# A change to a kernel

A Trainium2 kernel in raw Bass. Each change is traced through the code before it is run; then its result is given, and at the end why.

## The inputs

From the reference program:

~~~python
D_MODEL = 1024
BATCH = 1
SEQ = 512
DEPTH = 2
N_MIXERS = 3
EXPAND = 2
D_INNER = EXPAND * D_MODEL
GLA_HEADS = 4
GLA_DK = D_MODEL // GLA_HEADS
GLA_DV = D_INNER // GLA_HEADS
GLA_RANK = 16
GLA_GATE_NORM = 16.0
GLA_CHUNK = 64
DSA_HEADS = 16
DSA_HEAD_DIM = D_INNER // DSA_HEADS
IDX_HEADS = 8
IDX_DIM = 64
TOPK_MAX = 256
Q_BLOCK = 128
ATTN_SCALE = DSA_HEAD_DIM ** -0.5
INDEX_SCALE = (IDX_HEADS ** -0.5) * (IDX_DIM ** -0.5)
CONV_WIDTH = 31
ROPE_THETA = 500000.0
DSA_ROT_DIM = DSA_HEAD_DIM // 4
IDX_ROT_DIM = IDX_DIM // 4
PLE_DIM = 256
ALPHA = (2 * DEPTH) ** 0.25
BETA = (8 * DEPTH) ** -0.25
NORM_EPS = 1e-5
GLA_IN = 2 * GLA_HEADS * GLA_DK + 2 * D_INNER + GLA_RANK
DSA_IN = 2 * D_INNER + 2 * DSA_HEAD_DIM + IDX_HEADS * IDX_DIM + IDX_DIM + IDX_HEADS
CONV_IN = 3 * D_INNER
DEPTH_2 = 1
N_GROUPS = 5
HEAD_DIM = 64
GROUP_HEADS = 4
GROUP_W = GROUP_HEADS * HEAD_DIM
MIX_W = N_GROUPS * GROUP_W
N_MEM = 256
CHUNK = 128
CONV_K = 4
RWKV_DECAY_RANK = 16
EPS = 1e-6
def setup_inputs(seed=0):
    out = dict(first_inputs(seed))
    for name, value in second_inputs(seed + 1).items():
        if name != "x":
            out[name + "_2"] = value
    return out
def setup_inputs(seed=0):
    import zlib
    import numpy as np
    out = dict(_drawn_inputs(seed))
    spreads = {}
    factors = {'gla_b_a': 5.111,
     'gla_gn_g': 8.0,
     'sgu_norm_g_2': 24.543,
     'sgu_b_2': 11.357,
     'fox_q_g_2': 8.0,
     'fox_k_g_2': 8.0,
     'mlstm_conv_b_2': 24.234,
     'mlstm_i_b_2': 64.0,
     'mlstm_f_b_2': 39.76,
     'rwkv_w2_2': 7.352,
     'rwkv_a0_2': 6.832,
     'rwkv_k_k_2': 200.0,
     'rwkv_k_a_2': 3.127,
     'rwkv_ln_g_2': 9.198,
     'mem_norm_g_2': 8.0,
     'mem_q_g_2': 8.0,
     'mem_k_g_2': 8.0,
     'mlstm_out_g_2': 6.084}
    for name, (base, spread) in spreads.items():
        noise = np.random.default_rng([zlib.crc32(name.encode()), seed]).standard_normal(out[name].shape)
        drawn = base * np.exp(spread * noise) if base else spread * noise
        out[name] = jnp.asarray(drawn.astype(out[name].dtype))
    for name, factor in factors.items():
        out[name] = (out[name] * factor).astype(out[name].dtype)
    return out
~~~

## The kernel

This version passes the check below. Parts that the changes do not touch are left out, as marked.

~~~python
from contextlib import ExitStack
import numpy as np
import concourse.bass as bass
from concourse import mybir
from concourse.alu_op_type import AluOpType as ALU
F32 = mybir.dt.float32
F32R = mybir.dt.float32r
I32 = mybir.dt.int32
U32 = mybir.dt.uint32
ACT = mybir.ActivationFunctionType
AX = mybir.AxisListType.X
P = 128
# ... lines 13 to 15 left out
KD = D // P
DI = 2048
KI = DI // P
# ... lines 19 to 32 left out
        self.past = {}
# ... lines 34 to 59 left out
class Program:
# ... lines 61 to 63 left out
        self.sem = Semaphores(nc, self.ctx)
# ... lines 65 to 76 left out
        self.w_high_made, self.w_low_made = (self.ctx.enter_context(self.nc.semaphore(n)) for n in ("w_high_made", "w_low_made"))
# ... lines 78 to 97 left out
    def add_rows(self, w, tiles, a, b):
        sources, at = [], 0
        for first, last in tiles:
# ... lines 101 to 143 left out
    def split_low(self, pool, upto=None, parts=1, halved=None):
        while self.lows < self.highs and (upto is None or self.splits[self.lows] < upto):
            i, n = self.lows, self.splits[self.lows]
            _, k, cols, _, _ = self.chunks[n]
            pool.wait_ge(self.w_high_made, i + 1)
            low, whole, high = (self.slot(w, m % RING, k, cols) for w, m in ((self.w_low, i), (self.w_ring, n), (self.w_high, i)))
            steps = 2 if n == halved else parts
            for a in range(steps):
                if a and n == halved:
                    ins.then_inc(self.sem["half_low"], self.sem.add("half_low", 1))
                part = slice(a * k // steps, (a + 1) * k // steps)
                ins = self.nc.gpsimd.tensor_tensor(low[:, part], whole[:, part], high[:, part].bitcast(F32), ALU.subtract)
            ins.then_inc(self.w_low_made, 1)
            self.lows += 1
    def chunk(self, pe, n, half_low=None):
        _, k, cols, split, landed = self.chunks[n]
        if half_low is not None:
            pe.wait_ge(*half_low)
            return [self.slot(w, split % RING, k, cols) for w in (self.w_high, self.w_low)]
        if split is None:
            pe.wait_ge(self.w_landed[n % RING], landed)
            return self.slot(self.w_ring, n % RING, k, cols)
        pe.wait_ge(self.w_low_made, split + 1)
        return [self.slot(w, split % RING, k, cols) for w in (self.w_high, self.w_low)]
# ... lines 168 to 176 left out
    sem, past, add = g.sem, g.sem.past, g.sem.add
# ... lines 178 to 187 left out
    sem, past, add = g.sem, g.sem.past, g.sem.add
# ... lines 189 to 193 left out
    sem, past, add = g.sem, g.sem.past, g.sem.add
# ... lines 195 to 204 left out
def split_feature_major_pe(g, pe, before, src, nk, nt, banks, ks=None):
    sem, past, add = g.sem, g.sem.past, g.sem.add
# ... lines 207 to 213 left out
def split_feature_major_act(g, act, before, dst, nk, banks, scale=None, ks=None):
    sem, past, add = g.sem, g.sem.past, g.sem.add
# ... lines 216 to 219 left out
def split_feature_major_dve(g, dve, before, dst, nk, banks, scale=None, ks=None):
    sem, past, add = g.sem, g.sem.past, g.sem.add
# ... lines 222 to 226 left out
def phase_load(g):
    nc, t, ps = g.nc, g.t, g.ps
    NFQ = HALF + IDX_HALF
    sem, past, count, add = g.sem, g.sem.past, g.sem.count, g.sem.add
# ... lines 231 to 234 left out
    with ExitStack() as stack:
# ... lines 236 to 243 left out
        both = g.sb(stack, "both", [P, 2, NT, NFQ])
# ... lines 245 to 248 left out
        if block:
# ... lines 250 to 353 left out
            def _(pool):
# ... lines 355 to 369 left out
                g.split_low(pool)
# ... lines 371 to 396 left out
    g.sem.end_phase(barrier=False)
def phase_gla(g, mix_a, mix_b, gT, first):
    nc, t = g.nc, g.t
    sem, past, count, add = g.sem, g.sem.past, g.sem.count, g.sem.add
# ... lines 401 to 404 left out
    with ExitStack() as stack:
# ... lines 406 to 429 left out
        ps = g.ps
# ... lines 431 to 448 left out
        if block:
            @block.tensor
            def _(pe):
# ... lines 452 to 465 left out
                for c in range(4):
                    for half in range(HALVES):
                        opening = c == 0 and half == 0
                        if opening:
                            pe.wait_ge(*g.first_low)
                            w = [g.slot(part, 0, KD, CHUNK) for part in (g.w_high, g.w_low)]
                        else:
                            w = g.chunk(pe, c_v + HALVES * c + half)
                        done = "v_ready" if half == HALVES - 1 else "v_half"
                        for j in range(NT):
# ... lines 476 to 478 left out
                            if opening:
# ... lines 480 to 482 left out
                            for k in range(KD):
                                if opening and j == 0 and k == KD // 2:
# ... lines 485 to 489 left out
                        if opening:
# ... lines 491 to 528 left out
                for n in range(2 * NF):
                    if n % 2 == 0:
                        w = g.chunk(pe, c_q + n // 2)
# ... lines 532 to 545 left out
                for c in range(4):
                    for half in range(HALVES):
                        w = g.chunk(pe, c_z + HALVES * c + half)
                        done = "z_ready" if half == HALVES - 1 else "z_half"
                        for j in range(NT):
# ... lines 551 to 557 left out
                            if c and half == 1:
# ... lines 559 to 561 left out
                                split_feature_major_pe(g, pe, 0, v_tok, KI, NT, [0, 1, 2, 3], [4 * (c - 1) + j])
# ... lines 563 to 565 left out
                def last_turns(pe):
                    pe.wait_ge(*gated)
                    for k in range(KI - 4, KI):
                        for j in range(NT):
                            ins = nc.tensor.transpose(ps[:, 4 + k % 4, j * P:(j + 1) * P], v_tok[:, j, k * P:(k + 1) * P], g.ident[:])
                        ins.then_inc(turned_whole, 1)
                g.last_turns = last_turns
                g.gT_made = sem["turned_low"], past["turned_low"]
            @block.scalar
            def _(act):
# ... lines 576 to 647 left out
                for n in range(16):
# ... lines 649 to 654 left out
                    if n >= 4:
                        split_feature_major_act(g, act, 0, gT, KI, [0, 1, 2, 3], scale=g.col("gla_gn_g"), ks=[n - 4])
                    if n % 4 == 3:
                        g.split_high(act, c_z + n // 2 + 3)
                split_feature_major_act(g, act, 0, gT, KI, [4, 5, 6, 7], scale=g.col("gla_gn_g"), ks=range(KI - 4, KI))
            @block.vector
            def _(dve):
# ... lines 662 to 738 left out
                for n in range(16):
# ... lines 740 to 745 left out
                    if n >= 4:
                        split_feature_major_dve(g, dve, 0, gT, KI, [0, 1, 2, 3], scale=g.col("gla_gn_g"), ks=[n - 4])
                split_feature_major_dve(g, dve, 0, gT, KI, [4, 5, 6, 7], scale=g.col("gla_gn_g"), ks=range(KI - 4, KI))
            @block.gpsimd
            def _(pool):
                g.split_low(pool)
# ... lines 752 to 755 left out
    g.sem.end_phase(barrier=False)
def turn_token_tile_pe(g, pe, seen, src, j, banks):
    sem, past, add = g.sem, g.sem.past, g.sem.add
    for half, bank in enumerate(banks):
# ... lines 760 to 764 left out
    sem, past, add = g.sem, g.sem.past, g.sem.add
    for half, bank in enumerate(banks):
# ... lines 767 to 770 left out
    sem, past, add = g.sem, g.sem.past, g.sem.add
    for half, bank in enumerate(banks):
        dve.wait_ge(sem["turned_high"], past["turned_high"] + seen + half + 1)
        at = slice(half * KD // 2, (half + 1) * KD // 2), slice(j * P, (j + 1) * P)
        g.nc.vector.tensor_tensor(dst[1][:, at[0], at[1]], g.ps[:, bank, :].rearrange("p (k t) -> p k t", t=P), dst[0][:, at[0], at[1]].bitcast(F32),
                                  ALU.subtract).then_inc(sem["turned_low"], add("turned_low", 1))
def phase_post(g, layer, gT, first, then_norm, gT_at):
    nc, t = g.nc, g.t
    sem, past, count, add = g.sem, g.sem.past, g.sem.count, g.sem.add
    NH = D // COLS
    KP = 2
    HALVES = COLS // CHUNK
    LAST = NH * HALVES - 1
    ps = g.ps
    end = first + 2 * D // CHUNK + D // CHUNK
    gates = first + 2 * NH * HALVES
    x_from = t["x"][0].rearrange("(j p) d -> p j d", p=P) if layer == 0 else g.x_dram
    normed_banks = lambda j: (2 * (j % 2), 2 * (j % 2) + 1)
    final_banks = lambda j: (j, NT + j)
    with ExitStack() as stack:
        x = r = g.sb(stack, f"x{layer}", [P, NT, D])
        scaled = g.alias(f"x_scaled{layer}", [P, NT, D], F32, gT_at)
        early_ple = [(0, 0), (0, 1), (0, 2), (0, 3), (1, 0), (1, 1)]
        ple_bank = lambda u: NT + 1 + u // 2
        ple = g.alias(f"ple{layer}", [P, len(early_ple), COLS], F32, gT_at + 4 * NT * D)
        w_ple = g.sb(stack, f"w_ple{layer}", [P, KP, D])
        gain = g.sb(stack, f"gain{layer}", [P, D])
        shift = g.sb(stack, f"shift{layer}", [P, D])
        p_tok = g.sb(stack, f"p_tok{layer}", [P, NT, KP * P])
        next_gain = p_tok[:].rearrange("p j a -> p (j a)")
        pT = g.sb(stack, f"pT{layer}", [P, KP, T])
        gate = g.sb(stack, f"gate{layer}", [P, 2, COLS])
        stats = g.sb(stack, f"stats{layer}", [P, NT, NH, 6])
        moments = g.sb(stack, f"moments{layer}", [P, NT, 2])
        rstd = g.sb(stack, f"rstd_x{layer}", [P, NT])
        sumsq = g.sb(stack, f"sumsq_x{layer}", [P, NH, NT])
        block = g.block
        gT_made, gT_count = g.gT_made
        gT_done = gT_made, gT_count + KI
        last_turns = g.last_turns
        if block:
            @block.tensor
            def _(pe):
                def part(w, n, c, j):
                    cols = slice((n % HALVES) * CHUNK, (n % HALVES + 1) * CHUNK)
                    for k in range(KD):
# ... lines 817 to 834 stand in the diff
                        to_feature_major_pe(g, pe, (0, 0), p_tok, KP, NT, [6, 7])
                def normed(j):
                    if j == 0:
                        pe.wait_ge(sem["y_added"], past["y_added"] + NT)
                    elif j >= 2:
                        pe.wait_ge(sem["turned_low"], past["turned_low"] + 2 * (j - 1))
                    pe.wait_ge(sem["normed"], past["normed"] + j + 1)
                    turn_token_tile_pe(g, pe, 2 * j, r, j, normed_banks(j))
                wa = g.chunk(pe, first + 2 * LAST)
                for j in range(NT - 1):
                    part(wa, LAST, 0, j)
                wb = g.chunk(pe, first + 2 * LAST + 1)
                part(wb, LAST, 1, 0).then_inc(sem["y_last"], add("y_last", 1))
                part(wb, LAST, 1, 1).then_inc(sem["y_last"], add("y_last", 1))
                part(wa, LAST, 0, NT - 1).then_inc(sem["y_last_half"], add("y_last_half", 1))
                g.release("y_last_half")
                part(wb, LAST, 1, 2).then_inc(sem["y_last"], add("y_last", 1))
                normed(0)
                part(wb, LAST, 1, 3).then_inc(sem["y_last"], add("y_last", 1))
                g.release("y_last")
                normed(1)
                pe.wait_ge(sem["w_ple_landed"], past["w_ple_landed"] + 16)
                def embed(bank, n, j):
                    for k in range(KP):
                        ins = g.product(ps[:, bank, :], pT[:, k, j * P:(j + 1) * P], w_ple[:, k, n * COLS:(n + 1) * COLS], k == 0, k == KP - 1)
                    return ins
                def embed_early(u):
                    if u % 2 == 0:
                        pe.wait_ge(sem["y_added"], past["y_added"] + NT + ple_bank(u) - NT + 1)
                    else:
                        pe.wait_ge(sem["ple_copied"], past["ple_copied"] + u)
                    embed(ple_bank(u), *early_ple[u]).then_inc(sem["ple_early"], add("ple_early", 1))
                embed_early(0)
                turned_whole, turned_low = sem["turned_whole"], (sem["turned_low"], past["turned_low"] + 2 * NT)
                x_made = (sem["x_scaled"], past["x_scaled"]) if then_norm else (sem["x_added"], past["x_added"] + (NH - 1) * NT)
                add("turned_whole", 2 * NT)
                def final(pe, j):
                    pe.wait_ge(x_made[0], x_made[1] + j + 1)
                    for half, bank in enumerate(final_banks(j)):
                        for k in range(KD // 2):
                            at = (half * KD // 2 + k) * P
                            ins = nc.tensor.transpose(ps[:, bank, k * P:(k + 1) * P], (scaled if then_norm else x)[:, j, at:at + P], g.ident[:])
                        ins.then_inc(turned_whole, 1)
# ... lines 878 to 880 left out
                for n in range(NH):
                    for half in range(HALVES):
                        first_chunk = n == 0 and half == 0
                        w = g.chunk(pe, gates + HALVES * n + half, (sem["half_low"], past["half_low"] + 1) if first_chunk else None)
                        done = "gate_ready" if half == HALVES - 1 else "gate_half"
                        for j in range(NT):
# ... lines 887 to 895 left out
                            for k in range(KD):
                                if first_chunk and j == 0 and k == KD // 2:
                                    w = g.chunk(pe, gates)
# ... lines 899 to 1082 left out
            def _(pool):
                g.split_low(pool, gates + 1, halved=gates)
                pool.wait_ge(sem["normed"], past["normed"] + NT)
                g.split_low(pool)
# ... lines 1087 to 1098 left out
    g.sem.end_phase(barrier=False)
# ... lines 1100 to 1111 left out
def phase_dsa(g, qT, zT, gT, first):
    nc, t, ps = g.nc, g.t, g.ps
    sem, past, count, add = g.sem, g.sem.past, g.sem.count, g.sem.add
    IT = IDX_HEADS * IDX_DIM // P
    with ExitStack() as stack:
# ... lines 1117 to 1158 left out
        if block:
            @block.tensor
            def _(pe):
                w = g.chunk(pe, c_kv)
# ... lines 1163 to 1174 left out
                for i in range(IT):
                    if i % PER == 0:
                        w = g.chunk(pe, c_qi + i // PER)
# ... lines 1178 to 1182 left out
                w = g.chunk(pe, c_ki)
# ... lines 1184 to 1187 left out
                chunk = [None]
                def project(n, ks=range(KD)):
                    if n == 0 and 0 in ks:
                        chunk[0] = g.chunk(pe, c_heads, (sem["half_low"], past["half_low"] + 1))
                    elif n == 0:
                        chunk[0] = g.chunk(pe, c_heads)
                    elif n % PER == 0 and 0 in ks:
                        chunk[0] = g.chunk(pe, c_heads + n // PER)
                    w = chunk[0]
# ... lines 1197 to 1477 left out
            def _(pool):
# ... lines 1479 to 1494 left out
                def project(n):
                    if n % PER == PER - 1:
                        g.split_low(pool, c_heads + n // PER + 1 + RING)
                def turn_query(h):
                    turn(qT[0:R, h, :], R, "q_rotated")
                g.split_low(pool, c_heads + RING, halved=c_heads)
# ... lines 1501 to 1510 left out
                g.split_low(pool)
# ... lines 1512 to 1514 left out
    g.gT_made = sem["head_low"], past["head_low"]
    g.last_turns = lambda pe: None
    g.sem.end_phase(barrier=False)
# ... lines 1518 to 1535 left out
SECOND_CHUNKS = {"uA": [(A0, A0 + GW)], "vA": [(A0 + GW, A0 + 2 * GW)],
# ... lines 1537 to 1539 left out
                 "zA": [(A0 + 2 * GW, B0)], "zB": [(B0 + 3 * GW + GH, C0)],
# ... lines 1541 to 1544 left out
def phase_project(g, s, first):
    nc, t, ps = g.nc, g.t, g.ps
    sem, past, count, add = g.sem, g.sem.past, g.sem.count, g.sem.add
    w2 = {name: i for i, name in enumerate(SECOND_CHUNKS)}
    c_in = first
    end = first + len(w2)
    tiles = []
    def tok(c, col, width, engine, what):
        tiles.extend((w2[c], col, width, j, engine, what) for j in range(NT))
    def fm(c, col, n, engine, what, width=P):
        tiles.extend((w2[c], col + i * width, width, None, engine, (what, i)) for i in range(n))
# ... lines 1556 to 1560 left out
    fm("zA", 0, 2, "act", "zA")
    tiles.insert(-1, (w2["zA"], 0, 0, None, "dve", ("gates_turned", 0)))
# ... lines 1563 to 1572 left out
    for i, tile in enumerate(tiles):
        nth.append(sum(x[4] == tile[4] for x in tiles[:i + 1]))
    NB = 6
    with ExitStack() as stack:
        per = D // T
        mem = s.mixT[:, 2:2 + MT * per, :].rearrange("p (j k) n -> p j (k n)", j=MT)
        memT = s.memT
        msq = s.mixT[:, 4 * MT:4 * MT + per, :].rearrange("p a n -> p (a n)")
        gatesT = s.low[0:GATES, :]
        scaled_tiles = [what for _, _, _, _, _, what in tiles if what[0] in ("small", "qC", "kC", "rD", "kD", "vD", "zD")]
        shift_tile = {"rD": 0, "kD": 2, "vD": 4, "zD": 6}
        taps, mus = g.col("conv_w"), g.col("mus")
        keep = g.sb(stack, "keep", [P, 9])
        NG = 4 * GH
        heads_from = 5 * NT
        x = s.heads[:, :, 1:5, :]
        sq = [s.mixT[:, 4 * MT + half, :].rearrange("p (a d) -> p a d", d=GW) for half in range(2)]
        ss = s.head_ss
        mss = g.sb(stack, "mss", [P, MT])
        la = g.sb(stack, "log_abs", [P, NT, 2 * GH])
        lg = g.sb(stack, "log_gates", [P, NT, 2 * GH])
        nth_of = {what: nth[i] for i, (_, _, _, _, _, what) in enumerate(tiles)}
        sgu_turns, sgu_masks = 22, 24
        logs, cums, cum_copies = 30, 33, 34
        a_turns, a_rows, mu_turns, mu_copies = 35, 36, 37, 38
        gatings, gate_steps, gated_turns, gates_out = 39, 41, 42, 44
        mem_turns = 45
        low_tanh = 3 + [what for _, _, _, _, _, what in tiles].index(("small", 0))
        conv_silus = 3 + [what for _, _, _, _, _, what in tiles].index(("kC", 1))
        block = g.block
        final_turn, tile_ready, x_saved = g.final_turn, g.tile_ready, g.x_saved
        if block:
            @block.tensor
            def _(pe):
                def turn_memory(k):
                    if k == 0:
                        pe.wait_ge(sem["mem_scaled"], past["mem_scaled"] + MT)
                    if k < 2:
                        pe.wait_ge(sem["y_gated"], past["y_gated"] + k + 1)
                    else:
                        done = "memT_by_dve" if k % 2 else "memT_by_act"
                        pe.wait_ge(sem[done], past[done] + k // 2)
                    for jj in range(MT):
                        ins = nc.tensor.transpose(ps[:, 6 + k % 2, jj * P:(jj + 1) * P], mem[:, jj, k * P:(k + 1) * P], g.ident[:])
                    ins.then_inc(sem["mem_in_turned"], add("mem_in_turned", 1))
                for i, (c, col, width, j, engine, what) in enumerate(tiles):
                    if i == 0 or c != tiles[i - 1][0]:
                        w = g.chunk(pe, c_in + c)
                    if i == 0:
                        final_turn(pe, 0)
                    if i < NT - 1:
                        final_turn(pe, i + 1)
                    if i < NT:
                        tile_ready(pe, i)
                    if i >= NB:
                        pe.wait_ge(sem["projected_by_" + tiles[i - NB][4]], past["projected_by_" + tiles[i - NB][4]] + nth[i - NB])
                    if what[0] == "gates_turned":
                        pe.wait_ge(sem["projected_by_dve"], past["projected_by_dve"] + nth_of[("small", 0)])
                        for j in range(NT):
                            ins = nc.tensor.transpose(ps[:, i % NB, j * GATES:(j + 1) * GATES], gatesT[:, j * P:(j + 1) * P], g.ident[0:GATES, 0:GATES])
                    for k in range(KD if width else 0):
                        if j is None:
                            ins = g.split_product(ps[0:width, i % NB, :], columns(w, k, slice(col, col + width)), columns(g.xT, k), k == 0, k == KD - 1)
                        else:
                            ins = g.split_product(ps[:, i % NB, 0:width], columns(g.xT, k, slice(j * P, (j + 1) * P)), columns(w, k, slice(col, col + width)), k == 0, k == KD - 1)
                    ins.then_inc(sem["projected"], add("projected", 1))
                    if i + 1 == len(tiles) or tiles[i + 1][0] != c:
                        g.release("projected")
                    if i == sgu_turns:
                        pe.wait_ge(sem["w_sgu_landed"], past["w_sgu_landed"] + 16)
                        for h in range(GH):
                            ins = nc.tensor.transpose(ps[:, 6, h * P:(h + 1) * P], s.w_sgu[:, h, :], g.ident[:])
                        ins.then_inc(sem["w_sgu_turned"], add("w_sgu_turned", 1))
                    elif i == cums:
                        pe.wait_ge(sem["log_gates"], past["log_gates"] + 1)
                        for jj in range(NT):
                            for ii in range(jj + 1):
                                ins = g.product(ps[:, 7, jj * 2 * GH:(jj + 1) * 2 * GH], (g.ones if ii < jj else g.not_before)[:], lg[:, ii, :], ii == 0, ii == jj, check=False)
                        ins.then_inc(sem["cum_ready"], add("cum_ready", 1))
                    elif i == a_turns:
                        pe.wait_ge(sem["a_made"], past["a_made"] + 1)
                        for jj in range(NT):
                            ins = nc.tensor.transpose(ps[0:GH, 6, jj * P:(jj + 1) * P], s.a_tok[:, jj, :], g.ident[:])
                        ins.then_inc(sem["a_turned"], add("a_turned", 1))
                    elif i == mu_turns:
                        pe.wait_ge(sem["cum_copied"], past["cum_copied"] + 1)
                        pe.wait_ge(sem["mu_row"], past["mu_row"] + 1)
                        for jj in range(NT):
                            ins = nc.tensor.transpose(ps[:, 7, jj * GH:(jj + 1) * GH], s.mu_row[:, jj * P:(jj + 1) * P], g.ident[0:GH, 0:GH])
                        ins.then_inc(sem["mu_turned"], add("mu_turned", 1))
                    elif i == gatings:
                        pe.wait_ge(sem["mu_copied"], past["mu_copied"] + 1)
                        pe.wait_ge(sem["w_sgu_masked"], past["w_sgu_masked"] + 1)
                        pe.wait_ge(sem["cum_copied"], past["cum_copied"] + 1)
                        pe.wait_ge(sem["head_gained"], past["head_gained"] + NT)
                        for jj in range(NT):
                            for h in range(GH):
                                ins = g.product(ps[:, 6 + jj // 2, (jj % 2) * GW + h * HD:(jj % 2) * GW + (h + 1) * HD], s.w_sgu[:, h, :], s.heads[:, jj, 1, h * HD:(h + 1) * HD])
                        ins.then_inc(sem["sgu_mixed"], add("sgu_mixed", 1))
                    elif i == gated_turns:
                        pe.wait_ge(sem["sgu_y"], past["sgu_y"] + GH)
                        to_gated(g, pe, s.heads[:, :, 0, :], [6, 7])
                    elif mem_turns <= i < mem_turns + KD:
                        turn_memory(i - mem_turns)
            @block.scalar
            def _(act):
# ... lines 1679 to 1689 left out
                g.split_high(act, c_in + RING)
                last = 0
                for i, (c, col, width, j, engine, what) in enumerate(tiles):
                    if c != last:
                        g.split_high(act, c_in + c + RING)
# ... lines 1695 to 1749 left out
                    else:
                        tile = {"zA": 0, "zB": 2, "zC": 4, "zM": 6}[what[0]] + what[1]
# ... lines 1752 to 1756 left out
            def _(dve):
# ... lines 1758 to 1785 left out
                def branch_step(i):
                    if i == sgu_masks:
                        dve.wait_ge(sem["w_sgu_turned"], past["w_sgu_turned"] + 1)
                        nc.vector.tensor_tensor(s.w_sgu[:], ps[:, 6, :].rearrange("p (h t) -> p h t", h=GH),
                                                g.not_before[:].unsqueeze(1).to_broadcast([P, GH, P]), ALU.mult).then_inc(sem["w_sgu_masked"], add("w_sgu_masked", 1))
                    elif i == logs + 1:
                        dve.wait_ge(sem["gate_ln"], past["gate_ln"] + 1)
                        nc.vector.scalar_tensor_tensor(out=lg[:], in0=s.gates[:, :, 0:2 * GH], scalar=0.0, in1=la[:],
                                                       op0=ALU.min, op1=ALU.subtract).then_inc(sem["log_gates"], add("log_gates", 1))
                    elif i == cum_copies:
                        dve.wait_ge(sem["cum_ready"], past["cum_ready"] + 1)
                        cum = ps[:, 7, 0:NT * 2 * GH].rearrange("p (j h) -> p j h", j=NT)
                        nc.vector.tensor_copy(s.cum[:], cum).then_inc(sem["cum_copied"], add("cum_copied", 1))
                        dve.wait_ge(sem["cum_copied"], past["cum_copied"] + 1)
                        nc.vector.tensor_tensor(s.a_tok[:], s.gates[:, :, 2 * GH:3 * GH], s.cum[:, :, GH:2 * GH], ALU.subtract).then_inc(sem["a_made"], add("a_made", 1))
                    elif i == a_rows:
                        dve.wait_ge(sem["a_turned"], past["a_turned"] + 1)
                        nc.vector.tensor_copy(s.a_row, ps[0:GH, 6, :]).then_inc(sem["a_row"], add("a_row", 1))
                        dve.wait_ge(sem["a_row"], past["a_row"] + 1)
                        nc.vector.tensor_tensor_scan(s.mu_row, s.a_row, s.a_row, 0.0, ALU.max, ALU.max).then_inc(sem["mu_row"], add("mu_row", 1))
                    elif i == mu_copies:
                        dve.wait_ge(sem["mu_turned"], past["mu_turned"] + 1)
                        nc.vector.tensor_copy(s.mu[:], ps[:, 7, 0:NT * GH].rearrange("p (j h) -> p j h", j=NT)).then_inc(sem["mu_copied"], add("mu_copied", 1))
                        dve.wait_ge(sem["mu_copied"], past["mu_copied"] + 1)
                        nc.vector.tensor_tensor(s.floor[:], s.mu[:], s.cum[:, :, GH:2 * GH], ALU.add).then_inc(sem["m_made"], add("m_made", 1))
                    elif i == gate_steps:
                        dve.wait_ge(sem["sgu_mixed"], past["sgu_mixed"] + 1)
                        for h in range(GH):
                            u = s.heads[:, :, 0, h * HD:(h + 1) * HD]
                            mixed = ps[:, 6:8, :].rearrange("p b (j d) -> p (b j) d", j=2)[:, :, h * HD:(h + 1) * HD]
                            nc.vector.scalar_tensor_tensor(out=u, in0=mixed, scalar=g.col("sgu_b")[:, h:h + 1], in1=u, op0=ALU.add, op1=ALU.mult).then_inc(sem["sgu_y"], add("sgu_y", 1))
                    elif i == gates_out:
                        dve.wait_ge(sem["projected_by_act"], past["projected_by_act"] + nth_of[("zA", 1)])
                        gate_turned(g, dve, s, 0, 0, [6, 7])
                        for first, last in s.fox_keys:
                            n = last - first
                            keys = s.fox_key(first, last)
                            nc.vector.tensor_copy(keys[:, :, :, 0:HD], s.heads[:, :, 3, first * HD:last * HD].rearrange("p j (h d) -> p j h d", d=HD)).then_inc(sem["keys_made"], add("keys_made", 1))
                            nc.vector.tensor_scalar(keys[:, :, :, HD:HD + 1], s.cum[:, :, first:last].unsqueeze(3), -1.0, None, ALU.mult).then_inc(sem["keys_made"], add("keys_made", 1))
                    k = i - mem_turns - 1
                    if 0 <= k < KD and k % 2 == 1:
                        dve.wait_ge(sem["mem_in_turned"], past["mem_in_turned"] + k + 1)
                        nc.vector.tensor_scalar(memT[:, k, :], ps[:, 6 + k % 2, 0:N_MEM], g.col("mem_norm_g_2")[:, k:k + 1], None, ALU.mult).then_inc(sem["memT_by_dve"], add("memT_by_dve", 1))
                for i, (c, col, width, j, engine, what) in enumerate(tiles):
                    if i == 2 * NT + 2:
                        norm_memory()
                    norm_heads(i - heads_from)
                    branch_step(i)
                    if engine != "dve":
                        continue
                    src = ps[:, i % NB, :]
                    if i == 2 * NT:
                        dve.wait_ge(*x_saved)
                    dve.wait_ge(sem["projected"], past["projected"] + i + 1)
                    done = "projected_by_dve"
                    part = "projected_part"
                    if what == "qB":
                        nc.vector.tensor_copy(s.heads[:, j, 2, :], src[:, 0:GW]).then_inc(sem[done], add(done, 1))
                    elif what == "kB":
                        nc.vector.tensor_copy(s.heads[:, j, 3, :], src[:, 0:GW]).then_inc(sem[done], add(done, 1))
                    elif what == "vB":
                        nc.vector.tensor_copy(s.vB[:, j, :], src[:, 0:GW]).then_inc(sem[done], add(done, 1))
                    elif what[0] == "small":
                        dve.wait_ge(sem["scaled"], past["scaled"] + scaled_tiles.index(what) + 1)
                        nc.vector.scalar_tensor_tensor(out=s.low[0:SMALL, 1:], in0=src[0:SMALL, 0:T - 1], scalar=mus[0:SMALL, 8:9], in1=s.low[0:SMALL, 1:],
                                                       op0=ALU.mult, op1=ALU.add).then_inc(sem[done], add(done, 1))
                    elif what[0] == "gates_turned":
                        dve.wait_ge(sem["gate_bias_landed"], past["gate_bias_landed"] + 48)
                        nc.vector.tensor_tensor(s.gates[:], src[:, 0:NT * GATES].rearrange("p (j a) -> p j a", j=NT),
                                                s.gate_bias[:].unsqueeze(1).to_broadcast([P, NT, GATES]), ALU.add).then_inc(sem[done], add(done, 1))
                    elif what == "vC":
                        nc.vector.tensor_copy(s.vC[:, j, :, 0:HD], src[:, 0:GW].rearrange("p (h d) -> p h d", h=GH)).then_inc(sem[done], add(done, 1))
                    elif what == "qM":
                        nc.vector.tensor_copy(s.heads[:, j, 4, :], src[:, 0:GW]).then_inc(sem[done], add(done, 1))
                    elif what[0] in ("qC", "kC"):
                        tile = 2 * int(what[0] == "kC") + what[1]
                        dve.wait_ge(sem["scaled"], past["scaled"] + scaled_tiles.index(what) + 1)
                        for lag in range(1, CONV_K):
                            tap = (CONV_K - 1 - lag) * 4 + tile
                            if lag > 1:
                                dve.wait_ge(sem["convolved"], past["convolved"] + (CONV_K - 2) * tile + lag - 1)
                            ins = nc.vector.scalar_tensor_tensor(out=s.qkT[:, tile, lag:], in0=src[:, 0:T - lag], scalar=taps[:, tap:tap + 1], in1=s.qkT[:, tile, lag:],
                                                                 op0=ALU.mult, op1=ALU.add)
                            if lag < CONV_K - 1:
                                ins.then_inc(sem["convolved"], add("convolved", 1))
                        ins.then_inc(sem[done], add(done, 1))
                    else:
                        tile = shift_tile[what[0]] + what[1]
                        dve.wait_ge(sem["scaled"], past["scaled"] + scaled_tiles.index(what) + 1)
                        nc.vector.scalar_tensor_tensor(out=s.raw[:, tile, 1:], in0=src[:, 0:T - 1], scalar=mus[:, tile:tile + 1], in1=s.raw[:, tile, 1:],
                                                       op0=ALU.mult, op1=ALU.add).then_inc(sem[done], add(done, 1))
                dve.wait_ge(sem["low_rank_landed"], past["low_rank_landed"] + 32)
            @block.gpsimd
            def _(pool):
                g.split_low(pool)
            @block.sync
            def _(sp):
                sp.dma_start(mem[:], t["mem_2"][0].rearrange("(j p) d -> p j d", p=P)).then_inc(sem["mem_landed"], add("mem_landed", 16))
                for i, name in enumerate(("fox_f_b_2", "mlstm_f_b_2", "mlstm_i_b_2")):
                    sp.dma_start(s.gate_bias[:, i * GH:(i + 1) * GH], t[name].to_broadcast([P, GH])).then_inc(sem["gate_bias_landed"], add("gate_bias_landed", 16))
                for i, name in ((0, "sgu_norm_g_2"), (6, "rwkv_ln_g_2")):
                    sp.dma_start(s.gains[:, i, :], t[name].to_broadcast([P, GW])).then_inc(sem["gains_landed"], add("gains_landed", 16))
                for i, name in ((1, "fox_q_g_2"), (2, "fox_k_g_2"), (3, "mem_q_g_2"), (4, "mem_k_g_2")):
                    sp.dma_start(s.gains[:, i, :].rearrange("p (h d) -> p h d", h=GH), t[name].unsqueeze(1).to_broadcast([P, GH, HD])).then_inc(sem["gains_landed"], add("gains_landed", 16))
                g.load_chunks(sp, first + 2 * RING)
                sp.dma_start(s.w_sgu[:], t["sgu_w_2"][0].rearrange("g t s -> t g s")).then_inc(sem["w_sgu_landed"], add("w_sgu_landed", 16))
                sp.dma_start(s.w2[W_ROWS, :], t["rwkv_w2_2"][0]).then_inc(sem["low_rank_landed"], add("low_rank_landed", 16))
                sp.dma_start(s.w2[A_ROWS, :], t["rwkv_a2_2"][0]).then_inc(sem["low_rank_landed"], add("low_rank_landed", 16))
                g.load_chunks(sp)
    g.projected = {name: (sem[name], count[name]) for name in ("projected", "projected_by_act", "projected_by_dve", "memT_by_act", "memT_by_dve", "keys_made", "head_gained", "y_gated", "mu_row", "m_made", "low_tanh", "conv_silu", "a_made", "low_rank_landed", "pads")}
    g.sem.end_phase(barrier=False)
def to_gated(g, pe, y, banks, name="y"):
    sem, add = g.sem, g.sem.add
    for i in range(2):
        for j in range(NT):
            ins = g.nc.tensor.transpose(g.ps[:, banks[i], j * P:(j + 1) * P], y[:, j, i * P:(i + 1) * P], g.ident[:])
        ins.then_inc(sem[name + "_turned"], add(name + "_turned", 1))
def gate_turned(g, dve, s, mix_tile, z_tile, banks, name="y", gain=None):
    sem, past, add = g.sem, g.sem.past, g.sem.add
    for i in range(2):
        dve.wait_ge(sem[name + "_turned"], past[name + "_turned"] + i + 1)
        out, z = s.mixT[:, mix_tile + i, :], s.zT[:, z_tile + i, :]
        if gain is None:
            ins = g.nc.vector.tensor_tensor(out, g.ps[:, banks[i], :], z, ALU.mult)
        else:
            ins = g.nc.vector.scalar_tensor_tensor(out=out, in0=g.ps[:, banks[i], :], scalar=gain[:, i:i + 1], in1=z, op0=ALU.mult, op1=ALU.mult)
        ins.then_inc(sem[name + "_gated"], add(name + "_gated", 1))
def phase_fox(g, s, mem_chunk):
    nc, t, ps = g.nc, g.t, g.ps
    sem, past, count, add = g.sem, g.sem.past, g.sem.count, g.sem.add
    K = HD + 1
    PAIRS = GH // 2
    with ExitStack() as stack:
        prob = g.room[:, 0].rearrange("p (b j) n -> p b j n", b=2)
        probT = g.room[:, 1, 0:NT]
        qT = g.room[0:K, 1, NT:NT + GH]
        keys_room = g.sb(stack, "fox_kT", [P, GH, T])
        kT, kk_spread = keys_room[0:K], keys_room[:, 0:PAIRS, :]
        bias = g.sb(stack, "fox_bias", [P, T])
        peak = g.sb(stack, "fox_peak", [P, GH * NT])
# ... lines 1926 to 1934 left out
        if block:
            @block.tensor
            def _(pe):
                chunk = [None]
                def memory_product(n):
# ... lines 1940 to 1943 left out
                    if n % 4 == 0:
                        chunk[0] = g.chunk(pe, mem_chunk + half)
                    for k in range(part * KD // 2, (part + 1) * KD // 2):
                        ins = g.product(ps[:, 6 + half, j * GW:(j + 1) * GW], s.memT[:, k, j * P:(j + 1) * P], chunk[0][:, k, :], k == 0, k == KD - 1)
# ... lines 1948 to 2004 left out
                def low_product(i, bank, rows):
                    g.product(ps[:, bank, :], s.w2[rows, i * P:(i + 1) * P], s.low[rows, :]).then_inc(sem["low_in"], add("low_in", 1))
# ... lines 2007 to 2223 left out
def phase_branches(g, s):
    nc, t, ps = g.nc, g.t, g.ps
    sem, past, count, add = g.sem, g.sem.past, g.sem.count, g.sem.add
    PAIRS = GH // 2
    W = HD + 1
    with ExitStack() as stack:
# ... lines 2230 to 2255 left out
        if block:
            @block.tensor
            def _(pe):
# ... lines 2259 to 2271 left out
                def scores(p, tiles):
                    if tiles[0]:
                        pe.wait_ge(sem["weighted"], past["weighted"] + score_past(p, tiles[0], 0))
# ... lines 2275 to 2279 left out
                    for i in tiles:
# ... lines 2281 to 2387 left out
                    act.wait_ge(sem["before"], past["before"] + 1)
# ... lines 2389 to 2453 left out
            def _(dve):
# ... lines 2455 to 2468 left out
                def weighted(p, tiles):
                    for i in tiles:
# ... lines 2471 to 2507 left out
                    nc.vector.tensor_tensor(s.decay[:], s.log_decay[:], s.decay[:], ALU.subtract).then_inc(sem["before"], add("before", 1))
# ... lines 2509 to 2576 left out
    g.sem.end_phase(barrier=False)
def phase_rwkv(g, s, w_out):
    nc, t, ps = g.nc, g.t, g.ps
    sem, past, count, add = g.sem, g.sem.past, g.sem.count, g.sem.add
# ... lines 2581 to 2583 left out
    with ExitStack() as stack:
# ... lines 2585 to 2632 left out
        def _(pe):
# ... lines 2634 to 2754 left out
            chunk = [None]
            def early_out(u, parts=(0, 1)):
                c, j = early_units[u]
                if 0 in parts:
                    if j == 0:
                        chunk[0] = g.chunk(pe, w_out + c)
# ... lines 2761 to 2767 left out
                for i, k in enumerate(early_tiles):
                    if i // half not in parts:
                        continue
                    ins = g.split_product(ps[:, early_bank(u), 0:CHUNK], columns(s.mix_parts, k, slice(j * P, (j + 1) * P)), columns(chunk[0], i),
# ... lines 2772 to 2815 left out
            w = g.chunk(pe, w_out + D // CHUNK)
# ... lines 2817 to 2827 left out
        def _(act):
# ... lines 2829 to 2832 left out
            def mix_high(tiles):
                nc.scalar.activation(s.mix_parts[0][:, tiles, :], s.mixT[:, tiles, :], ACT.Copy).then_inc(sem["mix_high"], add("mix_high", 1))
# ... lines 2835 to 2881 left out
        def _(pool):
# ... lines 2883 to 2885 left out
            for i, tiles in enumerate(early):
                pool.wait_ge(sem["mix_high"], past["mix_high"] + i + 1)
                for k in range(tiles.start, tiles.stop):
                    mix_low(k)
                if i == 1:
                    g.split_low(pool, w_out + 1, 4)
            pool.wait_ge(sem["U_ready"], past["U_ready"] + NT)
            g.split_low(pool, w_out + D // CHUNK)
            pool.wait_ge(sem["y_final"], past["y_final"] + NT)
            g.split_low(pool)
# ... lines 2896 to 3036 left out
def second_block(g, first):
# ... lines 3038 to 3040 left out
    with ExitStack() as kept:
# ... lines 3042 to 3047 left out
        s.w2 = new("w2", [P, GW])
# ... lines 3049 to 3087 left out
def build(nc, t, out, upto=99, dump=None):
    g = Program(nc, t, out)
    with g.ctx:
# ... lines 3091 to 3095 left out
        g.ident, g.ones, g.not_before, g.after, g.same64, g.not_before64, g.after64 = (sb(name, [P, P]) for name in names)
# ... lines 3097 to 3108 left out
        g.ps = g.ctx.enter_context(nc.psum_tensor("ps", [P, 8, COLS], F32))
# ... lines 3110 to 3171 left out
        with ExitStack() as stack:
            mix_at = g.address()
            mix_a, mix_b = (g.sb(stack, f"mix_{n}", [P, KI, T]) for n in "ab")
            gT = [g.alias(f"gT_{part}", [P, KI, T], F32R, mix_at + 4 * KI * T * i) for i, part in enumerate(("high", "low"))]
# ... lines 3176 to 3207 left out
~~~

## The check

Each version is built for the chip and then run in the instruction-level simulator with its race detector on. The run must end, and the outputs must be finite and agree with the reference within bounds. A version can fail by a data race, a semaphore race, a deadlock, NaN or inf, wrong values, a read of memory that it has not written, or a refusal by the build. The simulator fills memory that was never written with NaN and refuses most reads of bytes that still belong to an earlier tile.

## Change 1, to the kernel above

~~~diff
--- before.py
+++ after.py
@@ -817,18 +817,19 @@
                         ins = g.split_product(ps[:, n // HALVES * NT + j, cols], columns(gT, c * KD + k, slice(j * P, (j + 1) * P)), columns(w, k),
                                               c == 0 and k == 0, c == 1 and k == KD - 1)
                     return ins
-                pe.wait_ge(gT_made, gT_count + KI - 4)
+                pe.wait_ge(gT_made, gT_count + KD)
                 for n in range(LAST):
                     if n == HALVES:
                         pe.wait_ge(sem["turned_by_act"], past["turned_by_act"] + KP // 2)
                         pe.wait_ge(sem["turned_by_dve"], past["turned_by_dve"] + KP // 2)
                     for c in range(2):
                         if n == 0 and c == 1:
-                            last_turns(pe)
                             pe.wait_ge(*gT_done)
                         w = g.chunk(pe, first + 2 * n + c)
                         for j in range(NT):
                             part(w, n, c, j).then_inc(sem["y_part"], add("y_part", 1))
+                            if n == 0 and c == 0 and j == 1:
+                                last_turns(pe)
                         g.release("y_part")
                     if n == 0:
                         pe.wait_ge(sem["p_landed"], past["p_landed"] + 16)
~~~

### Trace

1. Hunk, in order. (a) The opening PE wait of `phase_post` on `gT_made` drops from `gT_count + KI - 4` to `gT_count + KD`. (b) `last_turns(pe)` no longer stands before `pe.wait_ge(*gT_done)`. (c) It is called after the product of n = 0, c = 0, j = 1. Touched: `gT`, `turned_low`, `gated`, `turned_whole`, banks 0 to 3 (products), banks 4 to 7 (last transposes).

2. Numbers. KI = 16 and KD = 8. NT = 4 from the token tiles, and HALVES = 2 from the half-and-whole semaphore names. For n = 0 the product writes `ps[:, n // HALVES * NT + j, cols]`, which is bank j, for j = 0..3.

3. Does c = 0 read any `gT` tile that is not made? It reads `columns(gT, c * KD + k, ...)`, tiles 0..7. `split_feature_major_dve` makes one low part per tile in order, so `gT_count + 8` covers tiles 0..7, and each low part needs its high part. Tiles 8..15 are first read at c = 1, after `gT_done` at `gT_count + 16`. The data in `gT` is covered.

4. Could moving `last_turns` deadlock? It waits for `gated`, then transposes k = 12..15 into banks `4 + k % 4`. ACT and DVE need those transposes for their final `ks=range(KI - 4, KI)`. PE now issues them after two products. Those products need `turned_low` at 8 and chunk `first`. The ACT call `g.split_high(act, c_z + n // 2 + 3)` at n = 15 reaches `c_z + 10`; with eight z chunks and chunks in consecutive order, that is `first` and `first + 1`. It stands before ACT's final turns, so no cycle appears. `gT_done` at c = 1 comes after the call.

5. Do the banks of `last_turns` meet the products? Products of n = 0 use 0..3, transposes use 4..7. The `gated` wait is still in front of the transposes, and the open accumulation groups lie in other banks.

6. What else did the old count of 12 cover? In GLA, `split_feature_major_pe(... [0, 1, 2, 3], [4 * (c - 1) + j])` turns k = 0..11, one per step. Both `split_feature_major_act` and `split_feature_major_dve` use the same banks with `ks=[n - 4]`. First trip n = 4: k = 0, bank 0. Middle n = 11: k = 7, bank 3. Last n = 15: k = 11, bank 3. Tiles 8, 9, 10, 11 occupy banks 0, 1, 2, 3, the banks that the first products overwrite. Twelve low parts proved DVE's last read of these banks; eight prove reads only through k = 7.

7. Does the chunk wait order those reads? `g.chunk(pe, first)` waits for `w_low_made`, which follows `w_high_made`. If chunk `first` is split at n = 15, ACT issues that after its read of k = 11, so ACT is likely covered through its queue order. The pool's `split_low` waits only for `w_high_made`, so nothing there orders DVE directly.

8. Does `gated` order DVE? It comes after j = 0 and j = 1, so it cannot protect banks 0 and 1. Hidden ACT waits might cover some of those. For j = 3: DVE's n = 15 body first gates (lines 740 to 745 are left out), then calls the low split with `ks=[11]`. `gated` must be reachable before DVE's final four turns, since those need the transposes behind `gated`. The printed order puts the k = 11 read after the gating work of n = 15. A completed gating implies k = 10 was issued earlier, but not that k = 11 has been read.

9. Follow bank 3. DVE reaches n = 15, signals gating, then starts `turned_low` number 12 by reading bank 3. PE passes `gated`, issues the transposes into 4..7, product j = 2 to bank 2, then product j = 3 to bank 3. PE has waited only for `turned_low` at 8, and `pe.wait_ge(*gT_done)` is reached after the whole c = 0 loop. No semaphore orders DVE's read of bank 3 before the PE write. The Trainium skill's PSUM page says two engines on one bank and quadrant at once collide and must be guarded by semaphore.

10. The other layer sets `g.last_turns = lambda pe: None` and `head_low`; its banks are in omitted lines, so nothing is concluded there.

11. Weighing: data in `gT`, progress and the turn banks hold. The lowered wait removes the guard for DVE's reads of tiles 8..11. Bank 3 with k = 11 is unordered on the printed lines, banks 0 and 1 probably too. The forecast is that the race detector reports a PE write against a DVE read in PSUM before any value comparison.

Verdict before the run: it fails with a data race (chance of passing: 10 in 100).

### Result

The version failed with a data race.

~~~text
PsumBankConflict: PSUM bank conflict (core 0): PE WRITE(ps) and the earlier Activation READ(ps) both use PSUM bank 0, partitions 0-31, and nothing orders them: the earlier instruction is Activation instruction #192 and engine PE is only synchronized with Activation instructions through #190.
Prior Instruction I-2972 : ACT Activation wait:S[turned_whole_2]>=9 out=[dt.float32r@gT_high_325_set+4096:[[8192, 128], [1, 512]]] in=[dt.float32@ps_set:[[4096, 128], [1, 512]], 0, dt.float32@cols_set+8:[[128, 128], [1, 1]], 0] func=ActivationFunctionType.Copy  update:S[turned_high_2]++1
Current Instruction I-3407 :  PE Matmult wait:S[w_low_made]>=25 out=[dt.float32@ps_set:[[4096, 128], [1, 256]]] in=[dt.float32r@w_high_set:[[4096, 128], [1, 256]], dt.float32r@gT_high_325_set:[[8192, 128], [1, 128]]] start_tensor_calc=True stop_tensor_calc=False tile_size=(128, 128) tile_position=(0, 0) 
~~~

## Trying a fix

Step 6 found the lowered wait: PE I-3407 opens product j = 0 in bank 0, while ACT I-2972 reads it for k = 8 (offset 4096 = 8 * 512, `turned_whole_2` >= 9). Chunk `first` did not cover ACT, against step 7. Bank j needs low part 9 + j.

~~~diff
--- before.py
+++ after.py
@@ -828,4 +828,6 @@
                         w = g.chunk(pe, first + 2 * n + c)
                         for j in range(NT):
+                            if n == 0 and c == 0:
+                                pe.wait_ge(gT_made, gT_count + KD + j + 1)
                             part(w, n, c, j).then_inc(sem["y_part"], add("y_part", 1))
                             if n == 0 and c == 0 and j == 1:
~~~

Counts 9 to 12 release banks 0 to 3 one by one; each low part follows its high part, so both readers are covered. All four turns were issued in the z loop, so no wait cycle appears. The opening wait and the moved `last_turns` stay. In the other layer `head_low` reaches 12 only at j = 3; its banks are in left-out lines, which is the main remaining risk. Chance of passing: 82 in 100.

The patched version passed the check.

The run confirms that waits of 9 to 12, one per bank, close the conflict; the patched version was not run on a chip. It cures the fault and keeps both parts of the change, giving up only the start of products j = 0 to 3 at count 8. The kept opening wait at `gT_count + KD` is now redundant. That each low part follows its high part is a guess at left-out lines.

## Why change 1 failed

A wait that releases data may also be what releases a bank. Before the change the count `gT_count + KI - 4`, twelve, ordered the last reads of tiles 8 to 11 in banks 0 to 3 before the first products, although those products read only tiles 0 to 7.

The rule is in the message and in the Trainium skill's PSUM page: engines on one bank and quadrant need semaphore order. That page reports error 1004 and wrong read data for such overlaps, so on a chip the kernel could end with that error or with wrong values in `gT`; the failing version was not run on a chip.

The trace in hindsight. Step 6 decided it: tiles 8 to 11 share banks 0 to 3 with the first products, and a count of 8 reaches only k = 7.

Step 7 is not borne out in "so ACT is likely covered". The matmul already carries the chunk wait and is still not ordered after the tile 8 read, so the high part of chunk `first` was evidently made before that read. Step 4's placing of that split at n = 15 is therefore not borne out either. Step 11 is false in "a PE write against a DVE read": the reported read is Activation's, in bank 0.

Step 9's bank 3 pair was not reported; the patched version orders it by count 12 at j = 3. Step 4's finding of no cycle is supported in the simulator, since the patched version keeps `last_turns` in the same place. Step 3 relied on unprinted helper bodies.

To carry over. When a wait count is lowered because the consumer needs fewer data tiles, list also the PSUM banks and buffers whose earlier accesses by other engines the old count ordered. Match each against the next access that must come after them; here these were ACT and DVE reads before a PE write to the same bank.
